# Two transformer-style blocks with attention, pooling, convolution, MLPs and final norm

A Trainium2 kernel in raw Bass, and a series of changes to it. Each change is traced through the code, then its result is given.

The kernel streams weight chunks into a four-slot `raw` buffer; the scalar engine and the vector engine split each chunk into a high part `whi` and a low part `wlo`, and the tensor engine accumulates the products in the eight banks of `ps`. Every engine walks the same list of stages, panels and chunks and keeps its own `Counts`, from which the thresholds of its semaphore waits are computed. Panels alternate between the two halves of `ps`: `chunk` uses two banks of a half for an ordinary panel, and `paired_chunk` uses all four. The vector engine evacuates a closed panel into `full`, the scalar engine copies or activates it, the vector engine forms the low part for the next stage, and Pool does some elementwise work. `w_hi`, `w_lo`, `w_used`, `full_ready`, `act_done`, `low_done`, `pool_done` and `dve_mid` order these steps.

## The inputs

The reference program's inputs, by name, type and shape:

~~~text
x: float32 [1, 256, 2048]
positions: int32 [1, 256]
norm_mix: float32 [1, 2048]
norm_mlp: float32 [1, 2048]
final_norm: float32 [2048]
sb_w_qkv: float32 [1, 2048, 6144]
sb_w_o: float32 [1, 2048, 2048]
hg_w_in: float32 [0, 2048, 8192]
hg_lb_logits: float32 [1, 2048]
hg_g_norm: float32 [0, 128]
hg_w_o: float32 [0, 2048, 2048]
mla_w_dkv: float32 [0, 2048, 1344]
mla_q_norm: float32 [0, 768]
mla_kv_norm: float32 [0, 512]
mla_w_uq: float32 [0, 768, 3072]
mla_w_ukv: float32 [0, 512, 4096]
mla_w_o: float32 [0, 2048, 2048]
mlp_w1: float32 [1, 2048, 8192]
mlp_w2: float32 [1, 8192, 2048]
meta_tokens_2: float32 [16, 2048]
norm_mix_g_2: float32 [2048]
w_in_2: float32 [2048, 12288]
b_gate_2: float32 [4096]
pool_w_2: float32 [4, 512, 512]
pool_scale_2: float32 [2048]
conv_w_2: float32 [3, 2048]
conv_out_w_2: float32 [2048, 2048]
w_o_2: float32 [2048, 2048]
norm_ffn_g_2: float32 [2048]
w_gate_up_2: float32 [2048, 11264]
w_down_2: float32 [5632, 2048]
norm_final_g_2: float32 [2048]
~~~

## The kernel

This version passes the check below. Parts that the changes do not touch are left out, as marked.

~~~python
from contextlib import ExitStack
import concourse.bass as bass
from concourse import mybir
ALU = mybir.AluOpType
ACT = mybir.ActivationFunctionType
F32 = mybir.dt.float32
F32R = mybir.dt.float32r
P = 128
D = 2048
NT = D // P
T = 256
MT = T // P
M = 16
TW = M + T
HD = 128
HEADS = D // HD
GH = 4
KT = 4
PW = 512
JT = PW // P
CH = D // (KT * P)
D_FF = 4 * D
FFN = 5632
WINDOWS = (2, 4, 8, 16)
EPS = 1e-6
QK_SCALE = HD ** -0.5
RAW = 4
UK = 2
UNITS = KT // UK
SPLIT = 4
AHEAD = SPLIT
PIECES = NT // UK
X_PARTS = ((0, 1), (1, 2), (2, 3), (3, 4), (4, 6), (6, 8))
KINDS = {
# ... lines 35 to 60 left out
TWO_PARTS = dict(act=1, mid=1)
WIDE = dict([(f"u{g}", (M + 1 - w) // 2 * 2) for g, w in enumerate(WINDOWS)] + [("gc", M - 2), ("vv", M - 2)])
NORM_AT = (2, 3, 5)
NORM_CHUNK = 2
H_TURNS = ((0, 0), (0, 1), (0, 2), (1, 0))
NAMES = ("chunk", "full", "act", "low", "pool", "mid", "sq")
class Panel:
    def __init__(self, kind, weight, row0, col, chunks=CH, tile0=0, src=None, needs=None, pairs=False):
        self.kind, self.weight, self.row0, self.col = kind, weight, row0, col
        self.chunks, self.tile0, self.src, self.needs = chunks, tile0, src, needs
# ... lines 71 to 74 left out
ATTN = Panel("attn", None, 0, None)
class Stage:
    def __init__(self, name, iters, panels, index=None, norm=None, order=None, attn=None):
        self.name, self.iters, self.panels, self.norm = name, iters, panels, norm
        self.order = order or [(k, c) for k, p in enumerate(panels) for c in range(p.chunks)]
        self.attn = attn
        self.index = index or (lambda i, k: i * len(panels) + k)
def attn_steps(st, q):
    if st.attn is None:
        return []
    steps = [(g, st.attn + q - (8 * g + 4)) for g in range(HEADS // GH)]
    return [(g, s) for g, s in steps if 0 <= s <= 8]
def attn_over(st, q):
    return st.attn is None or st.attn + q - (8 * (HEADS // GH - 1) + 4) > 8
# ... lines 89 to 92 left out
    def at(self, name, more=0):
        v = self.n[name] + more
        return v if self.i is None else self.i * self.per[name] + v
# ... lines 96 to 114 left out
def make_stages():
    stages = []
    c = Counts()
    ready = {}
    def add(name, iters, panels, makes=None, norm=None, index=None):
        assert norm is None or iters == 1
        stages.append(Stage(name, iters, panels, index, norm))
        made = []
        for i in range(iters):
            for p in panels:
                c.n["chunk"] += p.chunks
                c.closed(p)
                if makes and p.kind in makes:
                    made.append(c.n["low"])
        ready[name] = made
        return made
    add("q", 1, [Panel("q", "w_qkv", 0, lambda i, g=g: g * PW, src="A", pairs=g >= 2) for g in range(4)], ("q",))
    kv = []
    o_ready = []
    for g in range(4):
        kv.append(Panel("k", "w_qkv", 0, lambda i, g=g: D + g * PW, src="A"))
        kv.append(Panel("v", "w_qkv", 0, lambda i, g=g: 2 * D + g * PW, src="A"))
    stages.append(Stage("kv", 1, kv, attn=0))
    for kind in ("k", "v", "k", "attn", "v", "k", "attn", "v", "k", "attn", "v", "attn"):
        c.event(kind)
        if kind == "attn":
            o_ready.append(c.n["low"])
    c.n["chunk"] += len(kv) * CH
    ready["kv"] = o_ready
    add("w_o", 1, [Panel("res", "w_o1", 0, lambda i, g=g: g * PW, src="B", needs="kv", pairs=g >= 2)
                   for g in range(4)], ("res",))
    stages[-1].order = ([(0, 0), (0, 1), (0, 2), (1, 0), (1, 1), (1, 2), (0, 3), (1, 3)] +
                        [(k, ch) for k in (2, 3) for ch in range(CH)])
    stages[-1].attn = len(kv) * CH
    for f in range(D_FF // D):
        if f == 0:
            add("w1_0", 1, [Panel("relu2", "w1", 0, lambda i, g=g: g * PW, src="C", needs="w_o", pairs=True)
# ... lines 152 to 159 left out
    add("u", 1, [Panel(f"u{g}", "w_in", 0, lambda i, g=g: g * PW, src="A", needs="w2_3") for g in range(4)],
        ("u0", "u1", "u2", "u3"), norm=1)
    def loop2(name, kind, weight, col0, src, needs=None, pairs=False, **kw):
        add(name, 2, [Panel(kind, weight, 0, lambda i, h=h: col0 + i * 2 * PW + h * PW, src=src, needs=needs,
                            pairs=pairs) for h in range(2)], (kind,), **kw)
    loop2("ga", "ga", "w_in", 4 * D, "A", pairs=True)
    add("pw", 1, [Panel("pw", "pool_w", g * PW, lambda i: 0, chunks=1, tile0=g * JT, src="B", needs="u")
                  for g in range(4)])
    loop2("gc", "gc", "w_in", 2 * D, "A")
    loop2("vv", "vv", "w_in", 3 * D, "A")
    loop2("gb", "gb", "w_in", 1 * D, "A", pairs=True)
    loop2("gbr", "gbr", "w_in", 5 * D, "A", pairs=True)
    add("co", 1, [Panel("co", "conv_out_w", 0, lambda i, g=g: g * PW, src="B", needs="gb", pairs=True)
                  for g in range(4)], ("co",))
    loop2("wo2", "resb", "w_o2", 0, "C", "co", pairs=True)
    def gate_up(name, d, n, j0=0, norm=None):
        return add(name, n, [Panel("gate", "w_gate_up", 0, lambda i: (d + i) * PW, src="B", needs="wo2", pairs=True),
                             Panel("up", "w_gate_up", 0, lambda i: FFN + (d + i) * PW, src="B", needs="wo2",
# ... lines 178 to 193 left out
def build(nc, x, meta, norm_mix, norm_mlp, final_norm, w_qkv, w_o1, w1, w2, norm_mix_2, w_in, b_gate,
# ... lines 195 to 199 left out
    with ExitStack() as ctx:
        top = [(nc.sbuf_base + 63) // 64 * 64]
        arena_bytes = 0
        def place(name, shape, dt=F32, at=None):
            size = 4
            for s in shape[1:]:
# ... lines 206 to 211 left out
        def sem(name):
            return ctx.enter_context(nc.semaphore(name))
# ... lines 214 to 244 left out
        G, _ = place("G", [P, NT, TW])
# ... lines 246 to 268 left out
        ctx.enter_context(nc.sbuf_tensor("arena", [P, arena_bytes // 4], F32))
        ps = ctx.enter_context(nc.psum_tensor("ps", [P, 8, 512], F32))
        V_MIX, V_MLP, V_FIN1, V_MIX2, V_FFN2, V_PS = (NT * i for i in range(6))
        V_BG, V_CV, V_END = 6 * NT, 8 * NT, 11 * NT
# ... lines 273 to 342 left out
        def cast(ap):
            return ap.bitcast(F32)
        def gain(v0, j):
            return vec[:, bass.ds(v0 + j * JT, JT)].unsqueeze(2).to_broadcast([P, JT, T])
        def rows(r, n):
            return r.unsqueeze(1).to_broadcast([P, JT, n])
        def tiles(buf, j, lo=0, n=T):
            return buf[:, bass.ds(j * JT, JT), lo:lo + n]
        def by_turns(row):
            return row.rearrange("p (a n) -> p n a", a=2)
        def parts_by_turns(rows_):
            return rows_.rearrange("p c (a n) -> p c n a", a=2)
        def in_halves(cols):
            return cols.rearrange("p b (a n) -> p b a n", a=2)
        def narrow(half):
            return ps[:, 4 * half:4 * half + 2, :].rearrange("p b (t n a) -> p (b t) a n", t=2, a=2)
        def token_bank(bank):
            return ps[:, bank, :].rearrange("p (n a) -> p a n", a=2)
# ... lines 361 to 364 left out
        def turned(half, part):
            return paired(half, part).rearrange("p b (n a) -> p b a n", a=2)
# ... lines 367 to 386 left out
        def _(sp):
# ... lines 388 to 399 left out
            def load_vectors():
# ... lines 401 to 404 left out
                sp.dma_start(gv[2 * NT:5 * NT, 1, :], conv_w.rearrange("k (t p) -> (k t) p", p=P)
                             ).then_inc(vec_landed, 16)
                sp.dma_start(meta_tok[:], meta).then_inc(meta_landed, 16)
            load_x(0)
            def body(st, i):
                for k, c in st.order:
                    p = st.panels[k]
                    src = dram[p.weight]
                    n = cnt.n["chunk"]
                    if n < CH and st.iters == 1:
                        if n > 0:
                            load_x(n + 2)
                        load_halves(n)
                        cnt.n["chunk"] += 1
                        continue
                    if n == RAW:
                        load_vectors()
                    if st.iters > 1 or n >= RAW:
                        sp.wait_ge(w_lo, cnt.at("chunk", 1 - RAW) * UNITS)
                    if st.name == "dn_2" and k == 0 and c == 0:
                        sp.dma_start(g_rows[:], norm_final_2.unsqueeze(0).to_broadcast([P, D])).then_inc(g_landed, 16)
                    r = p.row0 + c * KT * P
                    sp.dma_start(raw[:, n % RAW],
                                 src[r:r + KT * P, bass.ds(p.col(i), PW)].rearrange("(t p) n -> p t n", p=P)
                                 ).then_inc(raw_landed[n % RAW], 16)
                    cnt.n["chunk"] += 1
# ... lines 431 to 448 left out
        def unit_of(n, u):
            return (n * UNITS + u) % SPLIT
# ... lines 451 to 458 left out
        def _(act):
# ... lines 460 to 480 left out
            def piece_hi(i):
                act.wait_ge(x_full, i + 1)
                act.activation(a_hi[:, i * UK:(i + 1) * UK, M:TW], x_full_at(i), ACT.Copy).then_inc(x_hi, 1)
            def piece_out(i):
                act.activation(h[:, i * UK:(i + 1) * UK, :], x_bank(i), ACT.Copy).then_inc(x_out, 1)
            def first_panel():
                split_unit(0)
                act.wait_ge(x_full, 1)
                piece_out(0)
                split_unit(1)
# ... lines 491 to 508 left out
                               accum_out=stat[:, m:m + 1]).then_inc(ssq_ready, 1)
            def cross_out(p, half):
                if p.pairs:
                    act.wait_ge(w_used, cnt.at("chunk") * UNITS)
                    act.wait_ge(full_ready, cnt.at("full"))
                    act.wait_ge(low_done, cnt.at("low"))
                    act.activation(in_halves(full[:]), turned(half, 1), ACT.Copy).then_inc(act_done, 1)
            def evac(p, j):
                kind, two = p.kind, int(bool(p.pairs))
                dst = {"q": tiles(b_hi, j), "k": k_hi[:], "v": v_hi[:], "res": tiles(c_hi, j),
                       "res2": tiles(a_hi, j, M), "up": tiles(d_hi, j), "relu2": tiles(b_hi, j), "co": tiles(c_hi, j), "resb": tiles(b_hi, j),
                       "gb": tiles(b_hi, j), "attn": tiles(b_hi, j),
                       "u0": tiles(b_hi, j), "u1": tiles(b_hi, j), "u2": tiles(b_hi, j), "u3": tiles(b_hi, j)}
                if kind == "fin":
                    act.wait_ge(full_ready, cnt.at("full", 1))
                    for m in range(MT):
                        last = act.activation(y_sq[:, m], y_tok[:, m, j * PW:(j + 1) * PW], ACT.Square,
                                              accum_out=sq[:, m, j:j + 1])
                    last.then_inc(act_done, 1)
                    return
                if not KINDS[kind].get("act"):
                    return
                act.wait_ge(full_ready, cnt.at("full", 1))
                if kind == "ga":
                    act.activation(tiles(za, j), full[:], ACT.Sigmoid).then_inc(act_done, 1)
                elif kind == "gbr":
                    act.activation(tiles(G, j), full[:], ACT.Sigmoid).then_inc(act_done, 1)
                elif kind == "gate":
                    act.activation(S1[:, :, 0:T], U[:, :, 0:T], ACT.Sigmoid).then_inc(act_done, 1)
                else:
                    src = full[:].rearrange("p a b -> p (a b)").rearrange("p (a b) -> p a b", b=PW) if kind == "v" else full[:]
                    act.activation(dst[kind], src, ACT.Copy).then_inc(act_done, 1)
                if kind in ("res", "resb", "res2"):
                    act.wait_ge(sq_step, cnt.at("sq"))
                    act.activation(sqt, tiles(h, j), ACT.Square).then_inc(act_done, 1)
                    if kind == "res2":
                        act.activation(U[:, :, 0:T], U[:, :, 0:T], ACT.Square).then_inc(act_done, 1)
            def root(k):
                act.wait_ge(ms_ready, NORM_AT[k])
# ... lines 548 to 573 left out
            def body(st, i):
                for q, (k, c) in enumerate(st.order):
                    p = st.panels[k]
                    first = st.name == "q" and k == 0
                    if not first and not split_early[0]:
                        split_hi()
                    split_early[0] = False
                    cnt.n["chunk"] += 1
                    if st.norm is not None and k == 0 and c == NORM_CHUNK:
                        root(st.norm)
                    if st.name == "dn_2" and k == 3 and c == 0:
                        act.activation(ms[:, 1, 0:2], ms[:, 0, 0:2], ACT.Sqrt)
                    if st.name == "dn_0" and (k, c) in H_TURNS:
                        h_out(H_TURNS.index((k, c)))
                    for g, step in attn_steps(st, q):
                        if step == 7:
                            weights_hi(g)
                    if c == p.chunks - 1:
                        cross_out(p, k % 2)
                        if attn_over(st, q):
                            split_hi()
                            split_early[0] = True
                        evac(p, k // 2 if p.kind in ("k", "v") else st.index(i, k))
                        cnt.closed(p)
                    for g, step in attn_steps(st, q):
                        if step == 2:
                            softplus_ln(g)
                        if step == 4:
                            softplus_hi(g)
                        if step == 6:
                            weights_exp(g)
                        if step == 8:
                            evac(ATTN, g)
                            cnt.event("attn")
            def meta_high():
                act.wait_ge(meta_step, 2)
                act.activation(a_hi[:, :, 0:M], meta_f, ACT.Copy).then_inc(meta_hi, 1)
            run(act, cnt, body, ("w1_3", meta_high))
            for m in range(MT):
# ... lines 613 to 617 left out
                act.activation(tok_root[:, m:m + 1], sq[:, m, 3:4], ACT.Sqrt, bias=tok_ms[:, m:m + 1],
                               scale=1.0 / D).then_inc(y_root, 1)
                act.wait_ge(y_r, m + 1)
                act.wait_ge(pool_done, cnt.at("pool"))
                cols = slice(2 * PW, 3 * PW)
                act.activation(y_tok[:, m, cols], y_tok[:, m, cols], ACT.Copy,
                               scale=tok_r[:, m:m + 1]).then_inc(scaled_act, 1)
                act.wait_ge(scaled_act, m + 1)
                act.dma_start(out[0, m * P:(m + 1) * P, cols], y_tok[:, m, cols]).then_inc(stored, 16)
        @block.vector
        def _(dve):
            cnt = Counts()
            mid = [0]
            def step(ins):
                mid[0] += 1
                ins.then_inc(dve_mid, 1)
                dve.wait_ge(dve_mid, cnt.at("mid", mid[0]))
            def split_lo(ahead=AHEAD // UNITS):
                n = cnt.n["chunk"] + ahead
                if n >= n_chunks:
                    return
                dve.wait_ge(raw_landed[n % RAW], landed_count(cnt, ahead))
                for u in range(UNITS):
                    dve.wait_ge(w_hi, cnt.at("chunk", ahead) * UNITS + (u + 1))
                    s = unit_of(n, u)
                    dve.tensor_tensor(wlo[:, s], raw[:, n % RAW, u * UK:(u + 1) * UK, :], cast(whi[:, s]),
                                      ALU.subtract).then_inc(w_lo, 1)
            dve.memset(ones[:], 1.0).then_inc(consts, 1)
            dve.memset(acc[:], 0.0).then_inc(acc_zero, 1)
            dve.wait_ge(vec_t, 1)
            dve.tensor_copy(vec[:, 0:NT], ps[:, 5, 0:NT]).then_inc(vec_ready, 1)
            dve.wait_ge(vec_ready, 1)
            def piece(i):
                dve.wait_ge(tr_done, i + 1)
                g = vec[:, V_MIX + i * UK:V_MIX + (i + 1) * UK].unsqueeze(2).to_broadcast([P, UK, T])
                if i == 0:
                    dve.tensor_tensor(a_hi[:, 0:UK, M:TW], x_bank(0), g, ALU.mult).then_inc(x_hi, 1)
                dve.tensor_tensor(x_full_at(i), x_bank(i), g, ALU.mult).then_inc(x_full, 1)
                dve.wait_ge(x_full, i + 1)
            def piece_lo(i):
                dve.wait_ge(x_hi, i + 1)
# ... lines 659 to 673 left out
                token_rms()
                for i in range(PIECES, PIECES + 3):
                    split_unit(i + 1)
                token_rows()
            def vectors():
                dve.wait_ge(vec_t, 2)
                dve.tensor_copy(vec[:, 0:V_END], ps[:, 7, T:T + V_END]).then_inc(vec_ready, 1)
                dve.wait_ge(vec_ready, 2)
            def token_rms():
                dve.wait_ge(ssq_ready, 2)
                dve.tensor_scalar(stat[:, 2:4], stat[:, 0:2], 1.0 / D, EPS, ALU.mult, ALU.add).then_inc(ms_ready, 1)
                dve.wait_ge(root_ready, 1)
                dve.reciprocal(stat[:, 6:8], stat[:, 4:6]).then_inc(rstd_ready, 1)
                dve.wait_ge(rstd_ready, 1)
                for m in range(MT):
                    last = dve.tensor_scalar(S2[:, m, 0:P], ident[:], stat[:, 6 + m:7 + m], None, ALU.mult)
                last.then_inc(diag_ready, 1)
            def token_rows():
                dve.wait_ge(rr_mm, 1)
                dve.tensor_copy(rr[:, M:TW], ps[:, 7, 0:T]).then_inc(diag_ready, 1)
                dve.wait_ge(diag_ready, 2)
            def meta_operand():
                meta_raw = U[:, 0, 0:NT * M]
                dve.wait_ge(meta_t, 1)
                dve.tensor_copy(meta_raw, ps[:, 6, T:T + NT * M]).then_inc(meta_step, 1)
                dve.wait_ge(meta_step, 1)
                dve.tensor_tensor(meta_f, meta_raw.rearrange("p (t n) -> p t n", n=M),
                                  vec[:, V_MIX2:V_MIX2 + NT].unsqueeze(2).to_broadcast([P, NT, M]),
                                  ALU.mult).then_inc(meta_step, 1)
                dve.wait_ge(meta_step, 2)
                dve.tensor_tensor(U[:, 1, 0:NT * M], meta_raw, meta_raw, ALU.mult).then_inc(meta_step, 1)
                dve.wait_ge(meta_step, 3)
                dve.tensor_reduce(msum, U[:, 1, 0:NT * M].rearrange("p (t n) -> p n t", n=M), mybir.AxisListType.X,
                                  ALU.add).then_inc(meta_step, 1)
            def meta_low():
                dve.wait_ge(meta_hi, 1)
                dve.tensor_tensor(a_lo[:, :, 0:M], meta_f, cast(a_hi[:, :, 0:M]), ALU.subtract).then_inc(meta_step, 1)
            def z_out(g):
                dve.wait_ge(z_ready, g + 1)
                dve.wait_ge(meta_step, 4)
                if g > 0:
                    dve.wait_ge(aw_lo, g)
# ... lines 716 to 735 left out
            def softplus_lo(g):
                dve.wait_ge(sp_hi, g + 1)
                dve.tensor_tensor(p_lo, t2[:], cast(p_hi), ALU.subtract).then_inc(sp_lo, 1)
# ... lines 739 to 741 left out
            def attn_out(g):
# ... lines 743 to 745 left out
                for b, hd in ((2, 0), (6, 2)):
                    dve.tensor_copy(full[:, hd:hd + 2, 0:P], ps[:, b:b + 2, 0:P])
                    last = dve.tensor_copy(full[:, hd:hd + 2, P:T], ps[:, b:b + 2, T:T + P])
                last.then_inc(dve_mid, 1)
                dve.wait_ge(dve_mid, cnt.at("mid", 1))
                for b, hd in ((2, 0), (6, 2)):
                    last = dve.tensor_tensor(full[:, hd:hd + 2, P:T], full[:, hd:hd + 2, P:T], ps[:, b:b + 2, P:T],
# ... lines 753 to 755 left out
                cnt.event("attn")
            def norm(k):
                dve.wait_ge(norm_mm, k + 1)
                dve.tensor_scalar(ms[:, 0, M:TW], ps[:, 7, 0:T], 1.0 / D, EPS, ALU.mult, ALU.add).then_inc(ms_ready, 1)
                dve.wait_ge(root_ready, NORM_AT[k])
                if k != 1:
                    dve.reciprocal(rr[:, M:TW], ms[:, 1, M:TW]).then_inc(rstd_ready, 1)
                else:
                    dve.reciprocal(rr1[:], ms[:, 1, M:TW]).then_inc(norm_mid, 1)
# ... lines 765 to 771 left out
                    dve.wait_ge(root_ready, NORM_AT[k] + 1)
                    dve.reciprocal(rr[:], ms[:, 1, :]).then_inc(norm_mid, 1)
                    dve.wait_ge(norm_mid, 4)
                    dve.tensor_tensor(rr[:, M:TW], rr[:, M:TW], rr1[:], ALU.mult).then_inc(rstd_ready, 1)
                dve.wait_ge(rstd_ready, k + 2)
            def evac(p, half, j):
                kind, two = p.kind, int(bool(p.pairs))
                mid[0] = 0
                dve.wait_ge(w_used, cnt.at("chunk") * UNITS)
                dve.wait_ge(full_ready, cnt.at("full"))
                dve.wait_ge(act_done, cnt.at("act", two))
                dve.wait_ge(pool_done, cnt.at("pool", -KINDS["ga"]["pool"] * (3 - j) if kind == "pw" else 0))
                n, lay = narrow(half), in_halves
                r = rows(rr[:, M:TW], T)
                if p.pairs:
                    step(dve.tensor_tensor(in_halves(full[:]), turned(half, 0), in_halves(full[:]), ALU.add))
                    n, lay = full[:], lambda cols: cols
                if kind == "q":
                    views = [(full[:], n, r)] if p.pairs else [
                        (in_halves(full[:])[:, :, a, :], n[:, :, a, :], in_halves(r)[:, :, a, :]) for a in range(2)]
                    for y, z, scale in views:
                        last = dve.scalar_tensor_tensor(out=y, in0=z, scalar=QK_SCALE, in1=scale,
                                                        op0=ALU.mult, op1=ALU.mult)
                elif kind == "k":
                    last = dve.tensor_tensor(lay(full[:]), n, lay(r), ALU.mult)
                elif kind == "v":
                    for m in range(MT):
                        last = dve.tensor_scalar(full[:].rearrange("p (m t) n -> p m t n", m=MT)[:, m],
# ... lines 800 to 860 left out
            def first_sums():
                dve.wait_ge(act_done, cnt.at("act"))
                dve.tensor_reduce(tok_ms, sq[:, :, 0:3], mybir.AxisListType.X, ALU.add).then_inc(y_ms, 1)
                dve.wait_ge(y_ms, 1)
                dve.tensor_scalar(tok_ms, tok_ms, 1.0 / D, EPS, ALU.mult, ALU.add).then_inc(y_ms, 1)
            def last_half(half, m):
# ... lines 867 to 872 left out
                dve.wait_ge(g_landed, 16)
                dve.wait_ge(act_done, cnt.at("act"))
                dve.wait_ge(pool_done, cnt.at("pool"))
                dve.tensor_tensor(y_last[:, m, :], y_tok[:, m, cols], g_rows[:, cols], ALU.mult).then_inc(y_gain, 1)
                dve.wait_ge(y_gain, m + 1)
# ... lines 878 to 884 left out
            def low_part(p, j):
# ... lines 886 to 899 left out
                else:
                    lo, hi = tiles(a_lo, j, M), tiles(a_hi, j, M)
                dve.wait_ge(act_done, cnt.at("act", 1 + int(bool(p.pairs))))
                dve.tensor_tensor(lo, src, cast(hi), ALU.subtract).then_inc(low_done, 1)
            def add_squares(dst, squares, made):
                dve.wait_ge(act_done, cnt.at("act", made))
                dve.tensor_tensor(dst, dst, squares, ALU.add).then_inc(sq_step, 1)
            def after(p, j):
# ... lines 908 to 910 left out
                if kind in ("res", "resb"):
                    dve.wait_ge(tri_ready, 5 if kind == "res" else 7)
                    add_squares(acc[:], sqt, made)
                if kind == "res2":
# ... lines 915 to 917 left out
            folded = [0]
            def fold_sums(k):
                sums = (acc, acc2) if k == 1 else (acc,)
                dve.wait_ge(sq_step, cnt.n["sq"])
                for s in sums:
                    last = dve.tensor_tensor(s[:, 0:2, :], s[:, 0:2, :], s[:, 2:4, :], ALU.add)
                folded[0] += 1
                last.then_inc(sums_step, 1)
                dve.wait_ge(sums_step, folded[0])
                for s in sums:
                    last = dve.tensor_tensor(s[:, 0, :], s[:, 0, :], s[:, 1, :], ALU.add)
                last.then_inc(sums_ready, 1)
            split_early = [False]
            first_panel()
            def body(st, i):
                for q, (k, c) in enumerate(st.order):
                    p = st.panels[k]
                    for g, s in attn_steps(st, q):
                        if s == 5:
                            softplus_lo(g)
                    if st.norm is not None and k == 0 and c == NORM_CHUNK - 1:
                        fold_sums(st.norm)
                    if not (st.name == "q" and k == 0) and not split_early[0]:
                        split_lo()
                    split_early[0] = False
                    cnt.n["chunk"] += 1
                    if st.name == "q" and k == 1 and c == 2:
                        vectors()
                        meta_operand()
                    if st.norm is not None and k == 0 and c == NORM_CHUNK:
                        norm(st.norm)
                    if p.kind == "last" and c == 0:
                        first_sums()
                    if p.kind in ("sum", "fin") and c == p.chunks - 1:
                        row_sum(k % 2, st.index(i, k), k + 1 if st.name == "dn_0" else 4)
                        cnt.closed(p)
                        if p.kind == "sum":
                            split_lo()
                            split_early[0] = True
                    closes = p.kind not in ("sum", "fin", "last") and c == p.chunks - 1
                    if closes:
                        j = k // 2 if p.kind in ("k", "v") else st.index(i, k)
                        evac(p, k % 2, j)
                        if attn_over(st, q):
                            split_lo()
                            split_early[0] = True
                    for g, s in attn_steps(st, q):
                        if s == 1:
                            z_out(g)
                        if s == 3:
                            softplus_sum(g)
                        if s == 7:
                            weights_lo(g)
                    if closes:
                        after(p, j)
                        cnt.closed(p)
                    for g, s in attn_steps(st, q):
                        if s == 8:
                            attn_out(g)
# ... lines 977 to 980 left out
        def _(pool):
            cnt = Counts()
            pool.memset(ident[:], 0.0).then_inc(tri_ready, 1)
            pool.wait_ge(tri_ready, 1)
            pool.affine_select(out=ident[:], in_=ident[:], compare_op=ALU.not_equal, fill=1.0, base=0,
# ... lines 986 to 994 left out
            def conv(j):
                y, t = S1[:, :, 0:T], S2[:, :, 0:T]
                pool.wait_ge(full_ready, cnt.at("full", 1))
                for tap in range(3):
                    dst = y if tap == 0 else t
                    pool.tensor_tensor(dst, U[:, :, M - 2 + tap:TW - 2 + tap], gain(V_CV + tap * NT, j),
                                       ALU.mult).then_inc(pool_done, 1)
                    pool.wait_ge(pool_done, cnt.at("pool", 2 * tap if tap else 1))
                    if tap > 0:
                        pool.tensor_tensor(tiles(G, j) if tap == 2 else y, y, t, ALU.add).then_inc(pool_done, 1)
                        pool.wait_ge(pool_done, cnt.at("pool", 2 * tap + 1))
            def mask(t, before, after, g):
                pool.wait_ge(before, g + 1)
# ... lines 1008 to 1012 left out
            def evac(p, j):
                kind, two = p.kind, int(bool(p.pairs))
                if kind == "ga":
                    pool.wait_ge(rstd_ready, 3)
                    pool.tensor_tensor(tiles(h, j), tiles(h, j), rows(rr1[:], T), ALU.mult).then_inc(pool_done, 1)
                    pool.wait_ge(act_done, cnt.at("act", 1 + two))
                    pool.tensor_tensor(tiles(za, j), tiles(za, j), gain(V_PS, j), ALU.mult).then_inc(pool_done, 1)
                elif kind == "gate":
                    pool.wait_ge(act_done, cnt.at("act", 1 + two))
                    pool.tensor_tensor(S1[:, :, 0:T], S1[:, :, 0:T], U[:, :, 0:T], ALU.mult).then_inc(pool_done, 1)
                elif kind == "fin":
                    cols = slice(j * PW, (j + 1) * PW)
                    pool.wait_ge(g_landed, 16)
                    pool.wait_ge(act_done, cnt.at("act", 1))
                    pool.tensor_tensor(y_tok[:, :, cols], y_tok[:, :, cols],
                                       g_rows[:, cols].unsqueeze(1).to_broadcast([P, MT, PW]),
                                       ALU.mult).then_inc(pool_done, 1)
                elif kind == "vv":
                    conv(j)
            def body(st, i):
                for q, (k, c) in enumerate(st.order):
                    p = st.panels[k]
                    cnt.n["chunk"] += 1
                    if c == p.chunks - 1:
                        evac(p, k // 2 if p.kind in ("k", "v") else st.index(i, k))
                        cnt.closed(p)
                    for g, s in attn_steps(st, q):
                        if s == 4:
                            mask(t2, sp_raw, sp_full, g)
                        if s == 6:
                            mask(t1, a_exp, a_full, g)
                        if s == 8:
                            cnt.event("attn")
# ... lines 1046 to 1063 left out
        def _(pe):
# ... lines 1065 to 1069 left out
            def piece(i):
                pe.wait_ge(x_landed[x_part(i)], 16)
                if i >= 4:
                    pe.wait_ge(x_full, i - 3)
                    pe.wait_ge(x_out, i - 3)
                for t in range(UK):
                    for m in range(MT):
                        last = pe.transpose(x_bank(i)[:, t, m * P:(m + 1) * P],
                                            x_tok[:, m, (i * UK + t) * P:(i * UK + t + 1) * P], ident[:])
                last.then_inc(tr_done, 1)
            warm(5)
            pe.wait_ge(mix_landed, 16)
            pe.transpose(ps[:, 5, 0:NT], gm[:], ident[0:NT, 0:NT]).then_inc(vec_t, 1)
            warm(1)
            piece(0)
            warm(4)
            piece(1)
            def vectors():
                pe.wait_ge(vec_landed, 16 * 8)
                pe.wait_ge(diag_ready, 2)
                for b, v0, v1 in ((0, 0, V_BG), (1, V_BG, V_END)):
                    last = pe.transpose(ps[:, 7, T + v0:T + v1], gv[0:v1 - v0, b, :], ident[0:v1 - v0, 0:v1 - v0])
                last.then_inc(vec_t, 1)
            def meta_turn():
                pe.wait_ge(meta_landed, 16)
                pe.wait_ge(x_out, PIECES)
                for t in range(NT):
                    last = pe.transpose(ps[:, 6, T + t * M:T + (t + 1) * M], meta_tok[:, t * P:(t + 1) * P],
                                        ident[0:M, 0:M])
                last.then_inc(meta_t, 1)
            def token_rows():
                pe.wait_ge(diag_ready, 1)
                for m in range(MT):
                    last = pe.matmul(ps[:, 7, m * P:(m + 1) * P], ones[:], S2[:, m, 0:P], start=(m == 0),
                                     stop=(m == MT - 1), skip_group_check=True)
                last.then_inc(rr_mm, 1)
            bufs = {"A": (a_buf, M), "B": (b_buf, 0), "C": (c_buf, 0), "D": (d_buf, 0)}
            def paired_chunk(p, c, half):
                n = cnt.n["chunk"]
                buf, off = bufs[p.src]
                tok = slice(off, off + T)
                if p.needs:
                    pe.wait_ge(low_done, ready[p.needs][c if p.chunks > 1 else p.tile0 // JT])
                for u in range(UNITS):
                    pe.wait_ge(w_hi, cnt.at("chunk") * UNITS + (u + 1))
                    for j in range(JT):
                        for kt in range(UK):
                            pe.matmul(ps[:, 4 * half + j, :].rearrange("p (c n a) -> p c n a", c=2, a=2),
                                      whi[:, unit_of(n, u), kt, j * P:(j + 1) * P],
                                      parts_by_turns(buf[:, :, p.tile0 + c * KT + u * UK + kt, tok]),
                                      start=c == 0 and u == 0 and kt == 0, stop=False, skip_group_check=True)
                    pe.wait_ge(w_lo, cnt.at("chunk") * UNITS + (u + 1))
                    for j in range(JT):
                        for kt in range(UK):
                            last = pe.matmul(ps[:, 4 * half + j, T:2 * T], wlo[:, unit_of(n, u), kt, j * P:(j + 1) * P],
                                             by_turns(buf[:, 0, p.tile0 + c * KT + u * UK + kt, tok]), start=False,
                                             stop=c == p.chunks - 1 and u == UNITS - 1 and kt == UK - 1,
                                             skip_group_check=True)
                    last.then_inc(w_used, 1)
                cnt.n["chunk"] += 1
            def chunk(p, c, half):
                n = cnt.n["chunk"]
                if p.needs:
                    pe.wait_ge(low_done, ready[p.needs][c if p.chunks > 1 else p.tile0 // JT])
                buf, off = bufs[p.src]
                hi, lo = buf[:, 0], buf[:, 1]
                for u in range(UNITS):
# ... lines 1137 to 1156 left out
                    else:
                        wide_ = p.kind in WIDE
                        lo_col = WIDE[p.kind] if wide_ else 0
                        tok = slice(lo_col, TW) if wide_ else slice(off, off + T)
                        if wide_:
                            outs = [ps[:, 4 * half + j, lo_col:TW] for j in range(JT)]
                        else:
                            outs = [ps[:, 4 * half + j // 2, (j % 2) * T:(j % 2 + 1) * T] for j in range(JT)]
                        products = [(kt, x, j) for j in range(JT) for kt, x in kts]
                        for part in (hi, lo):
                            if part is lo and p.kind == "q" and n < CH:
                                pe.wait_ge(x_lo, c * UNITS + u + 1)
                            for kt, x, j in products:
                                pe.matmul(outs[j], whi[:, s, kt, j * P:(j + 1) * P], by_turns(part[:, x, tok]),
                                          start=first and kt == 0 and part is hi and (wide_ or j % 2 == 0),
                                          stop=False, skip_group_check=True)
                        if p.kind == "q" and n < CH and c * UNITS + u + 2 < PIECES:
                            piece(c * UNITS + u + 2)
                        pe.wait_ge(w_lo, cnt.at("chunk") * UNITS + (u + 1))
                        for j in range(JT):
                            for kt, x in kts:
                                last = pe.matmul(outs[j], wlo[:, s, kt, j * P:(j + 1) * P], by_turns(hi[:, x, tok]),
                                                 start=False, stop=stop and kt == UK - 1, skip_group_check=True)
                    last.then_inc(w_used, 1)
                cnt.n["chunk"] += 1
            hb = (2, 3, 6, 7)
            def scores(g):
# ... lines 1184 to 1212 left out
            def values(g):
# ... lines 1214 to 1229 left out
                last.then_inc(o_ready, 1)
            def norm(k):
                pe.wait_ge(sums_ready, k + 1)
                last = pe.matmul(ps[:, 7, 0:T], ones[:], acc[:, 0, :], start=True, stop=True, skip_group_check=True)
                if k == 1:
                    pe.wait_ge(meta_step, 5)
                    pe.matmul(ps[:, 6, 0:M], ones[:], msum, start=True, stop=True, skip_group_check=True)
                    last = pe.matmul(ps[:, 6, M:TW], ones[:], acc2[:, 0, :], start=False, stop=True,
# ... lines 1238 to 1249 left out
            def last_chunks(p, half):
                n = cnt.n["chunk"]
                units = [(unit_of(n, u), n * UNITS + u + 1, p.tile0 + KT + u * UK) for u in range(2 * UNITS)]
                for c in (1, 2):
                    pe.wait_ge(low_done, ready[p.needs][c])
                for m in range(MT):
                    tok = slice(m * P, (m + 1) * P)
# ... lines 1257 to 1271 left out
            def banks_free(st, k):
                back = -1
                if st.name == "q" and k < 2:
                    return
                if st.name == "kv" and k >= 2 and k % 2 == 0 or st.name == "w_o" and k == 0:
                    back = -2
                if st.name == "w_o" and k == 1:
                    back = 0
                if st.name == "pw" and k == 1:
                    pe.wait_ge(dve_mid, cnt.at("mid", 1 - KINDS["ga"]["mid"] - TWO_PARTS["mid"]))
                    return
                pe.wait_ge(full_ready, cnt.at("full", back))
            def body(st, i):
                for q, (k, c) in enumerate(st.order):
                    p = st.panels[k]
                    if p.kind == "last" and c > 0:
                        if c == 1:
                            last_chunks(p, k % 2)
                        continue
                    if c == 0:
                        banks_free(st, k)
                        if st.name == "q" and k == 1:
                            pe.wait_ge(vec_ready, 1)
                        if st.name == "u" and k == 0:
                            pe.wait_ge(meta_step, 5)
                        if st.norm == 1 and k == 1:
                            pe.wait_ge(norm_mid, 3)
                        elif st.norm is not None and k == 1:
                            pe.wait_ge(ms_ready, NORM_AT[st.norm])
                    if p.pairs:
                        paired_chunk(p, c, k % 2)
                    else:
                        chunk(p, c, k % 2)
                    if st.name == "q" and k == 1 and c == 0:
                        token_rows()
                    if st.name == "q" and k == 1 and c == 1:
                        vectors()
                        meta_turn()
                    if st.name == "dn_0" and (k, c) in H_TURNS:
                        if (k, c) == H_TURNS[0]:
                            gated[0] = cnt.n["full"]
                        turn_h(H_TURNS.index((k, c)))
                    if st.norm is not None and k == 0 and c == NORM_CHUNK:
                        norm(st.norm)
                    if c == p.chunks - 1:
                        cnt.closed(p)
                    for g, s in attn_steps(st, q):
                        if s == 1:
                            scores(g)
                        if s == 6:
                            suffix_sums(g)
                        if s == 8:
                            values(g)
                            cnt.event("attn")
            run(pe, cnt, body)
_INS = ["x", "meta_tokens_2", "norm_mix", "norm_mlp", "final_norm", "sb_w_qkv", "sb_w_o", "mlp_w1", "mlp_w2",
        "norm_mix_g_2", "w_in_2", "b_gate_2", "pool_w_2", "pool_scale_2", "conv_w_2", "conv_out_w_2", "w_o_2",
        "norm_ffn_g_2", "w_gate_up_2", "w_down_2", "norm_final_g_2"]
def kernel(**inputs):
# ... lines 1331 to 1335 left out
    for name in _INS:
        a = np.ascontiguousarray(inputs[name])
        arrays[f"in_{name}_dram"] = a
        args.append(nc.dram_tensor(f"in_{name}_dram", a.shape, mybir.dt.from_np(a.dtype), kind="ExternalInput").ap())
    out = nc.dram_tensor("out_dram", (1, T, D), F32, kind="ExternalOutput").ap()
# ... lines 1341 to 1344 left out
~~~

## The check

Each version is built for the chip and then run in the instruction-level simulator with its race detector on. The run must end, and the outputs must be finite and agree with the reference within bounds. A version can fail by a data race (a PSUM bank conflict among them), a semaphore race, a deadlock, NaN or inf, wrong values, a read of memory that it has not written, or a refusal by the build. The simulator fills memory that was never written with NaN and refuses most reads of bytes that still belong to an earlier tile.

## Change 1, to the kernel above

~~~diff
--- before.py
+++ after.py
@@ -141,8 +141,7 @@
             o_ready.append(c.n["low"])
     c.n["chunk"] += len(kv) * CH
     ready["kv"] = o_ready
-    add("w_o", 1, [Panel("res", "w_o1", 0, lambda i, g=g: g * PW, src="B", needs="kv", pairs=g >= 2)
-                   for g in range(4)], ("res",))
+    add("w_o", 1, [Panel("res", "w_o1", 0, lambda i, g=g: g * PW, src="B", needs="kv") for g in range(4)], ("res",))
     stages[-1].order = ([(0, 0), (0, 1), (0, 2), (1, 0), (1, 1), (1, 2), (0, 3), (1, 3)] +
                         [(k, ch) for k in (2, 3) for ch in range(CH)])
     stages[-1].attn = len(kv) * CH
~~~

The change drops pairing from the last two w_o panels, so all four run through chunk and are evacuated from narrow(half). Two things are to be checked: whether the act, mid and low counts for these panels agree with every wait on act_done, dve_mid and low_done, and whether the ps banks that chunk writes for panels 2 and 3 have been fully read before banks_free lets them start.

`TWO_PARTS = dict(act=1, mid=1)` names what a pair adds: the Copy in `cross_out`, under `if p.pairs:`, and the `step(dve.tensor_tensor(in_halves(full[:]), turned(half, 0), in_halves(full[:]), ALU.add))`, under the same test. Unpaired, the scalar engine's first increment for the panel is the Copy into `tiles(c_hi, j)` and its second is the Square. The vector engine's `evac` then waits with `two` = 0, and `low_part` waits for `1 + int(bool(p.pairs))` = 1 step, which is that Copy. `low_done` rises once per panel either way, so `ready["w_o"]` keeps four entries. The counts agree with the waits.

`chunk` writes bank `4 * half + j // 2`: banks 0 and 1 for panel 2, banks 4 and 5 for panel 3. At (2, 0) panels 0 and 1 are closed and `back` is -1, so panel 0, which used banks 0 and 1, has been evacuated. At (3, 0) the same rule covers panel 1 in banks 4 and 5. Attention group 3 reaches step 8 at q = 4 and uses banks 2, 3, 6 and 7, which neither panel touches.

Verdict: it passes the check.

Result: the version passed the check.

## Change 2, to the kernel above

~~~diff
--- before.py
+++ after.py
@@ -1112,8 +1112,8 @@
                     pe.wait_ge(low_done, ready[p.needs][c if p.chunks > 1 else p.tile0 // JT])
                 for u in range(UNITS):
                     pe.wait_ge(w_hi, cnt.at("chunk") * UNITS + (u + 1))
-                    for j in range(JT):
-                        for kt in range(UK):
+                    for kt in range(UK):
+                        for j in range(JT):
                             pe.matmul(ps[:, 4 * half + j, :].rearrange("p (c n a) -> p c n a", c=2, a=2),
                                       whi[:, unit_of(n, u), kt, j * P:(j + 1) * P],
                                       parts_by_turns(buf[:, :, p.tile0 + c * KT + u * UK + kt, tok]),
~~~

The change swaps the two inner loops of the whi products in paired_chunk, so that kt is outermost and j innermost. Two things are to be checked: whether the start=True matmul of each ps bank still precedes every other product accumulated in that bank, and whether the w_hi wait before the loops covers every whi slice read in the new order.

Each `j` of `paired_chunk` has a bank to itself, `ps[:, 4 * half + j, :]`, and the flag is `start=c == 0 and u == 0 and kt == 0`. In the new order the first four matmuls of a panel are kt = 0 with j = 0 to 3, all four with start. The PSUM page of the Trainium skill says that such a matmul clears the written-bits of its own bank only, so the start of j = 1 leaves the sum in j = 0's bank alone. The four kt = 1 products follow, and the `wlo` products into `T:2 * T` come after them with `start=False`. Within every bank the sequence is still kt = 0, then kt = 1, so the start comes first.

The wait `pe.wait_ge(w_hi, cnt.at("chunk") * UNITS + (u + 1))` stands before both loops and counts whole units. `split_lo` uses the same count before it reads all of `whi[:, s]`, both kt included. The eight slices read are the same eight of `unit_of(n, u)`. `last` is still set in the `wlo` loop, so `w_used` still follows every read.

Verdict: it passes the check.

Result: the version passed the check.

## Change 3, to the kernel above

This one passes the check and is taken as given; a later change starts from it.

~~~diff
--- before.py
+++ after.py
@@ -1162,7 +1162,7 @@
                             outs = [ps[:, 4 * half + j, lo_col:TW] for j in range(JT)]
                         else:
                             outs = [ps[:, 4 * half + j // 2, (j % 2) * T:(j % 2 + 1) * T] for j in range(JT)]
-                        products = [(kt, x, j) for j in range(JT) for kt, x in kts]
+                        products = [(kt, x, j) for kt, x in kts for j in range(JT)]
                         for part in (hi, lo):
                             if part is lo and p.kind == "q" and n < CH:
                                 pe.wait_ge(x_lo, c * UNITS + u + 1)
@@ -1173,8 +1173,8 @@
                         if p.kind == "q" and n < CH and c * UNITS + u + 2 < PIECES:
                             piece(c * UNITS + u + 2)
                         pe.wait_ge(w_lo, cnt.at("chunk") * UNITS + (u + 1))
-                        for j in range(JT):
-                            for kt, x in kts:
+                        for kt, x in kts:
+                            for j in range(JT):
                                 last = pe.matmul(outs[j], wlo[:, s, kt, j * P:(j + 1) * P], by_turns(hi[:, x, tok]),
                                                  start=False, stop=stop and kt == UK - 1, skip_group_check=True)
                     last.then_inc(w_used, 1)
~~~

## Change 4, on top of change 2

~~~diff
--- before.py
+++ after.py
@@ -128,7 +128,7 @@
                     made.append(c.n["low"])
         ready[name] = made
         return made
-    add("q", 1, [Panel("q", "w_qkv", 0, lambda i, g=g: g * PW, src="A", pairs=g >= 2) for g in range(4)], ("q",))
+    add("q", 1, [Panel("q", "w_qkv", 0, lambda i, g=g: g * PW, src="A") for g in range(4)], ("q",))
     kv = []
     o_ready = []
     for g in range(4):
@@ -141,8 +141,7 @@
             o_ready.append(c.n["low"])
     c.n["chunk"] += len(kv) * CH
     ready["kv"] = o_ready
-    add("w_o", 1, [Panel("res", "w_o1", 0, lambda i, g=g: g * PW, src="B", needs="kv", pairs=g >= 2)
-                   for g in range(4)], ("res",))
+    add("w_o", 1, [Panel("res", "w_o1", 0, lambda i, g=g: g * PW, src="B", needs="kv") for g in range(4)], ("res",))
     stages[-1].order = ([(0, 0), (0, 1), (0, 2), (1, 0), (1, 1), (1, 2), (0, 3), (1, 3)] +
                         [(k, ch) for k in (2, 3) for ch in range(CH)])
     stages[-1].attn = len(kv) * CH
@@ -780,17 +779,16 @@
                 dve.wait_ge(w_used, cnt.at("chunk") * UNITS)
                 dve.wait_ge(full_ready, cnt.at("full"))
                 dve.wait_ge(act_done, cnt.at("act", two))
-                dve.wait_ge(pool_done, cnt.at("pool", -KINDS["ga"]["pool"] * (3 - j) if kind == "pw" else 0))
+                dve.wait_ge(pool_done, cnt.at("pool"))
                 n, lay = narrow(half), in_halves
                 r = rows(rr[:, M:TW], T)
                 if p.pairs:
                     step(dve.tensor_tensor(in_halves(full[:]), turned(half, 0), in_halves(full[:]), ALU.add))
                     n, lay = full[:], lambda cols: cols
                 if kind == "q":
-                    views = [(full[:], n, r)] if p.pairs else [
-                        (in_halves(full[:])[:, :, a, :], n[:, :, a, :], in_halves(r)[:, :, a, :]) for a in range(2)]
-                    for y, z, scale in views:
-                        last = dve.scalar_tensor_tensor(out=y, in0=z, scalar=QK_SCALE, in1=scale,
+                    for a in range(2):
+                        last = dve.scalar_tensor_tensor(out=lay(full[:])[:, :, a, :], in0=n[:, :, a, :],
+                                                        scalar=QK_SCALE, in1=lay(r)[:, :, a, :],
                                                         op0=ALU.mult, op1=ALU.mult)
                 elif kind == "k":
                     last = dve.tensor_tensor(lay(full[:]), n, lay(r), ALU.mult)
@@ -935,12 +933,12 @@
                     for g, s in attn_steps(st, q):
                         if s == 5:
                             softplus_lo(g)
-                    if st.norm is not None and k == 0 and c == NORM_CHUNK - 1:
-                        fold_sums(st.norm)
                     if not (st.name == "q" and k == 0) and not split_early[0]:
                         split_lo()
                     split_early[0] = False
                     cnt.n["chunk"] += 1
+                    if st.norm is not None and k == 0 and c == NORM_CHUNK - 1:
+                        fold_sums(st.norm)
                     if st.name == "q" and k == 1 and c == 2:
                         vectors()
                         meta_operand()
@@ -1119,8 +1117,8 @@
                                       parts_by_turns(buf[:, :, p.tile0 + c * KT + u * UK + kt, tok]),
                                       start=c == 0 and u == 0 and kt == 0, stop=False, skip_group_check=True)
                     pe.wait_ge(w_lo, cnt.at("chunk") * UNITS + (u + 1))
-                    for j in range(JT):
-                        for kt in range(UK):
+                    for kt in range(UK):
+                        for j in range(JT):
                             last = pe.matmul(ps[:, 4 * half + j, T:2 * T], wlo[:, unit_of(n, u), kt, j * P:(j + 1) * P],
                                              by_turns(buf[:, 0, p.tile0 + c * KT + u * UK + kt, tok]), start=False,
                                              stop=c == p.chunks - 1 and u == UNITS - 1 and kt == UK - 1,
@@ -1162,7 +1160,7 @@
                             outs = [ps[:, 4 * half + j, lo_col:TW] for j in range(JT)]
                         else:
                             outs = [ps[:, 4 * half + j // 2, (j % 2) * T:(j % 2 + 1) * T] for j in range(JT)]
-                        products = [(kt, x, j) for j in range(JT) for kt, x in kts]
+                        products = [(kt, x, j) for kt, x in kts for j in range(JT)]
                         for part in (hi, lo):
                             if part is lo and p.kind == "q" and n < CH:
                                 pe.wait_ge(x_lo, c * UNITS + u + 1)
@@ -1173,8 +1171,8 @@
                         if p.kind == "q" and n < CH and c * UNITS + u + 2 < PIECES:
                             piece(c * UNITS + u + 2)
                         pe.wait_ge(w_lo, cnt.at("chunk") * UNITS + (u + 1))
-                        for j in range(JT):
-                            for kt, x in kts:
+                        for kt, x in kts:
+                            for j in range(JT):
                                 last = pe.matmul(outs[j], wlo[:, s, kt, j * P:(j + 1) * P], by_turns(hi[:, x, tok]),
                                                  start=False, stop=stop and kt == UK - 1, skip_group_check=True)
                     last.then_inc(w_used, 1)
~~~

The change unpairs all q and w_o panels, puts kt outermost in three more matmul loops, makes the pw evacuation wait for all counted pool_done steps, and moves fold_sums after split_lo. Two things are to be checked: whether split_lo can finish without sums_ready, which fold_sums now raises after it, and whether start in chunk clears each shared ps bank before either j has a partial sum there.

`fold_sums` now runs at k = 0, c = 1, after `split_lo`, which there splits the chunk two ahead, c = 3. `split_lo` waits on `raw_landed` and `w_hi`. The scalar engine calls `split_hi` at c = 1, while `root` comes only at c = 2. With four unit slots, c = 3 reuses the slots of c = 1, and the tensor engine awaits `sums_ready` only in `norm`, after its chunk c = 2. So `split_lo` ends without `sums_ready`. `fold_sums` waits on `cnt.n["sq"]`, which the chunk increment does not alter.

In the printed branch of `chunk`, a kind in `WIDE` has a bank for each j, with its own start at kt = 0; for the other kinds j = 0 and 1 share one bank, j = 2 and 3 another, and start needs `first`, kt = 0, `hi` and `j % 2 == 0`. The order is now kt = 0 over all j, then kt = 1. The start of j = 0 clears its bank before j = 1 writes, j = 2 does so for j = 3, and no later product has start.

The remaining edits hold: an unpaired q panel has `lay = in_halves`, and the full `pool_done` count is what pw panel 3 already awaited.

Verdict: it passes the check.

Result: the version passed the check.

## Change 5, on top of change 3

~~~diff
--- before.py
+++ after.py
@@ -128,7 +128,7 @@
                     made.append(c.n["low"])
         ready[name] = made
         return made
-    add("q", 1, [Panel("q", "w_qkv", 0, lambda i, g=g: g * PW, src="A", pairs=g >= 2) for g in range(4)], ("q",))
+    add("q", 1, [Panel("q", "w_qkv", 0, lambda i, g=g: g * PW, src="A", pairs=g >= 1) for g in range(4)], ("q",))
     kv = []
     o_ready = []
     for g in range(4):
@@ -163,7 +163,8 @@
         add(name, 2, [Panel(kind, weight, 0, lambda i, h=h: col0 + i * 2 * PW + h * PW, src=src, needs=needs,
                             pairs=pairs) for h in range(2)], (kind,), **kw)
     loop2("ga", "ga", "w_in", 4 * D, "A", pairs=True)
-    add("pw", 1, [Panel("pw", "pool_w", g * PW, lambda i: 0, chunks=1, tile0=g * JT, src="B", needs="u")
+    add("pw", 1, [Panel("pw", "pool_w", g * PW, lambda i: 0, chunks=1, tile0=g * JT, src="B", needs="u",
+                         pairs=True)
                   for g in range(4)])
     loop2("gc", "gc", "w_in", 2 * D, "A")
     loop2("vv", "vv", "w_in", 3 * D, "A")
@@ -512,6 +513,8 @@
                     act.wait_ge(w_used, cnt.at("chunk") * UNITS)
                     act.wait_ge(full_ready, cnt.at("full"))
                     act.wait_ge(low_done, cnt.at("low"))
+                    if p.kind == "pw":
+                        act.wait_ge(act_done, cnt.at("act"))
                     act.activation(in_halves(full[:]), turned(half, 1), ACT.Copy).then_inc(act_done, 1)
             def evac(p, j):
                 kind, two = p.kind, int(bool(p.pairs))
@@ -677,7 +680,7 @@
                 token_rows()
             def vectors():
                 dve.wait_ge(vec_t, 2)
-                dve.tensor_copy(vec[:, 0:V_END], ps[:, 7, T:T + V_END]).then_inc(vec_ready, 1)
+                dve.tensor_copy(vec[:, 0:V_END], ps[:, 3, T:T + V_END]).then_inc(vec_ready, 1)
                 dve.wait_ge(vec_ready, 2)
             def token_rms():
                 dve.wait_ge(ssq_ready, 2)
@@ -1088,19 +1091,19 @@
                 pe.wait_ge(vec_landed, 16 * 8)
                 pe.wait_ge(diag_ready, 2)
                 for b, v0, v1 in ((0, 0, V_BG), (1, V_BG, V_END)):
-                    last = pe.transpose(ps[:, 7, T + v0:T + v1], gv[0:v1 - v0, b, :], ident[0:v1 - v0, 0:v1 - v0])
+                    last = pe.transpose(ps[:, 3, T + v0:T + v1], gv[0:v1 - v0, b, :], ident[0:v1 - v0, 0:v1 - v0])
                 last.then_inc(vec_t, 1)
             def meta_turn():
                 pe.wait_ge(meta_landed, 16)
                 pe.wait_ge(x_out, PIECES)
                 for t in range(NT):
-                    last = pe.transpose(ps[:, 6, T + t * M:T + (t + 1) * M], meta_tok[:, t * P:(t + 1) * P],
+                    last = pe.transpose(ps[:, 2, T + t * M:T + (t + 1) * M], meta_tok[:, t * P:(t + 1) * P],
                                         ident[0:M, 0:M])
                 last.then_inc(meta_t, 1)
             def token_rows():
                 pe.wait_ge(diag_ready, 1)
                 for m in range(MT):
-                    last = pe.matmul(ps[:, 7, m * P:(m + 1) * P], ones[:], S2[:, m, 0:P], start=(m == 0),
+                    last = pe.matmul(ps[:, 3, m * P:(m + 1) * P], ones[:], S2[:, m, 0:P], start=(m == 0),
                                      stop=(m == MT - 1), skip_group_check=True)
                 last.then_inc(rr_mm, 1)
             bufs = {"A": (a_buf, M), "B": (b_buf, 0), "C": (c_buf, 0), "D": (d_buf, 0)}
@@ -1112,15 +1115,15 @@
                     pe.wait_ge(low_done, ready[p.needs][c if p.chunks > 1 else p.tile0 // JT])
                 for u in range(UNITS):
                     pe.wait_ge(w_hi, cnt.at("chunk") * UNITS + (u + 1))
-                    for j in range(JT):
-                        for kt in range(UK):
+                    for kt in range(UK):
+                        for j in range(JT):
                             pe.matmul(ps[:, 4 * half + j, :].rearrange("p (c n a) -> p c n a", c=2, a=2),
                                       whi[:, unit_of(n, u), kt, j * P:(j + 1) * P],
                                       parts_by_turns(buf[:, :, p.tile0 + c * KT + u * UK + kt, tok]),
                                       start=c == 0 and u == 0 and kt == 0, stop=False, skip_group_check=True)
                     pe.wait_ge(w_lo, cnt.at("chunk") * UNITS + (u + 1))
-                    for j in range(JT):
-                        for kt in range(UK):
+                    for kt in range(UK):
+                        for j in range(JT):
                             last = pe.matmul(ps[:, 4 * half + j, T:2 * T], wlo[:, unit_of(n, u), kt, j * P:(j + 1) * P],
                                              by_turns(buf[:, 0, p.tile0 + c * KT + u * UK + kt, tok]), start=False,
                                              stop=c == p.chunks - 1 and u == UNITS - 1 and kt == UK - 1,
@@ -1278,7 +1281,7 @@
                 if st.name == "w_o" and k == 1:
                     back = 0
                 if st.name == "pw" and k == 1:
-                    pe.wait_ge(dve_mid, cnt.at("mid", 1 - KINDS["ga"]["mid"] - TWO_PARTS["mid"]))
+                    pe.wait_ge(dve_mid, cnt.at("mid", 1 - KINDS["ga"]["mid"] - 2 * TWO_PARTS["mid"]))
                     return
                 pe.wait_ge(full_ready, cnt.at("full", back))
             def body(st, i):
@@ -1292,6 +1295,11 @@
                         banks_free(st, k)
                         if st.name == "q" and k == 1:
                             pe.wait_ge(vec_ready, 1)
+                            pe.wait_ge(x_out, PIECES)
+                            pe.wait_ge(x_full, PIECES)
+                        if st.name == "q" and k == 2:
+                            pe.wait_ge(vec_ready, 2)
+                            pe.wait_ge(meta_step, 1)
                         if st.name == "u" and k == 0:
                             pe.wait_ge(meta_step, 5)
                         if st.norm == 1 and k == 1:
~~~

The change pairs q panel 1 and the pw panels, moves several start-up transposes and matmuls to ps banks 2 and 3, reorders paired_chunk, and adjusts waits. Two things are to be checked: whether the vector engine's token_rows and meta_operand read the banks that the tensor engine's token_rows and meta_turn write, and whether the dve_mid count in banks_free marks the last ga panel's banks as read.

The tensor engine's `token_rows` now writes `ps[:, 3, ...]`, and `vectors` writes and reads bank 3. The vector engine's `token_rows` still copies `ps[:, 7, 0:T]` after `rr_mm`. Panel 1 of q is now paired with half = 1, so `paired_chunk` writes banks 4 to 7. After chunk c = 0 the tensor engine raises `rr_mm` and goes straight on to c = 1; it awaits `diag_ready` 2 only in `vectors()`, after that chunk. The `w_lo` waits of c = 1 concern units 10 and 11, which `first_panel` splits before `token_rows()`. Nothing orders the copy against that chunk's products of j = 3 into bank 7, such as the `wlo` product into `T:2 * T`. The PSUM page counts this as a collision even at disjoint columns, and the row factors are not in that bank at all.

`meta_operand` likewise reads bank 6 while `meta_turn` writes bank 2, but it runs only at (1, 2), later.

In `banks_free`, pw panel 0 adds one pair step, and the second `TWO_PARTS["mid"]` removes it. The target remains the last ga panel's pair add, which follows its `cross_out`; that place holds. The race is in bank 7.

Verdict: it fails with a data race.

Result: the version failed with a data race.

~~~text
PsumBankConflict: PSUM bank conflict (core 0): DVE READ(ps) and the earlier PE WRITE(ps) both use PSUM bank 7, partitions 0-31, and nothing orders them: the earlier instruction is PE instruction #285 and engine DVE is only synchronized with PE instructions through #269. Two engines may not access one 2048-byte PSUM bank within the same 32-partition quadrant at the same time, reads included and whether or not their bytes overlap (here partitions 0-127 on PE and 0-127 on DVE): the bank is one single-ported RAM per partition and the hardware does not arbitrate. On trn2 the NEFF runs to completion and NRT reports TRAINIUM_NC_ERROR_TYPE_PSUM_COLLISION (NRT_EXEC_COMPLETED_WITH_ERR, code 1004), a colliding read can return corrupted data and a colliding Activation or DVE write is mostly dropped; measured for every pairing of a PE write, an Activation read or write and a DVE read or write in one block, clean across quadrants and across banks. Order the two with a semaphore wait, or put them on different banks. (neuron-cc's scheduler fences such pairs, in a pass concourse does not run; Tile serializes the accesses to each PSUM bank.)
[cut]
~~~
